# A change to a kernel

A Trainium2 kernel in raw Bass. Each change is traced through the code before it is run; then its result is given, and at the end why.

## The inputs

From the reference program:

~~~python
D_MODEL = 1024
BATCH = 1
SEQ = 256
DEPTH = 2
N_MIXERS = 2
N_GDN_LAYERS = (DEPTH + 1) // 2
N_SB_LAYERS = DEPTH // 2
GDN_HEAD_DIM = 128
GDN_QK_HEADS = D_MODEL // 128
GDN_V_HEADS = 2 * GDN_QK_HEADS
GDN_KEY_DIM = GDN_QK_HEADS * GDN_HEAD_DIM
GDN_VAL_DIM = GDN_V_HEADS * GDN_HEAD_DIM
GDN_CONV_K = 4
GDN_CONV_DIM = 2 * GDN_KEY_DIM + GDN_VAL_DIM
GDN_IN_DIM = GDN_CONV_DIM + GDN_VAL_DIM + 2 * GDN_V_HEADS
GDN_CHUNK = 64
SB_HEAD_DIM = 128
SB_HEADS = D_MODEL // SB_HEAD_DIM
SB_DIM = SB_HEADS * SB_HEAD_DIM
SB_BLOCK = 128
FF_DIM = 7 * D_MODEL // 2
N_EXPERTS = 8
TOP_K = 2
DEEPNORM_ALPHA = (2.0 * DEPTH) ** 0.25
DEEPNORM_BETA = (8.0 * DEPTH) ** -0.25
LN_EPS = 1e-5
RMS_EPS = 1e-6
kernel_name = 'hybrid_gdn_stickbreak_moe_deepnorm'
~~~

The reference program's inputs, by name, type and shape:

~~~text
x: float32 [1, 256, 1024]
gdn_w_in: float32 [1, 1024, 6176]
gdn_conv_w: float32 [1, 4, 4096]
gdn_a_log: float32 [1, 16]
gdn_dt_bias: float32 [1, 16]
gdn_norm_w: float32 [1, 128]
gdn_w_out: float32 [1, 2048, 1024]
sb_w_in: float32 [1, 1024, 3072]
sb_w_out: float32 [1, 1024, 1024]
ffn_w_gate: float32 [1, 1024, 3584]
ffn_w_up: float32 [1, 1024, 3584]
ffn_w_down: float32 [1, 3584, 1024]
moe_router: float32 [1, 1024, 8]
moe_w_gate: float32 [1, 8, 1024, 3584]
moe_w_up: float32 [1, 8, 1024, 3584]
moe_w_down: float32 [1, 8, 3584, 1024]
ln_g: float32 [2, 2, 1024]
ln_b: float32 [2, 2, 1024]
~~~

## The kernel

This version passes the check below. Parts that the changes do not touch are left out, as marked.

~~~python
from contextlib import ExitStack
import concourse.bass as bass
from concourse import mybir
ALU = mybir.AluOpType
ACT = mybir.ActivationFunctionType
AX_X = mybir.AxisListType.X
F32 = mybir.dt.float32
F32R = mybir.dt.float32r
I32 = mybir.dt.int32
ds = bass.ds
P = 128
SEQ = 256
NT = SEQ // P
D = 1024
KD = D // P
QK = 8
VH = 16
HPG = 4
QPG = HPG // 2
GROUPS = 2
# ... lines 21 to 24 left out
FF = 3584
FC = FF // 512
NE = 8
# ... lines 28 to 39 left out
A_UNITS = 24
OUT_UNITS = 8
FFN_UNITS = 6 * FC
SBIN_UNITS = 12
SBOUT_UNITS = 4
U_OUT = A_UNITS
U_FFN = U_OUT + OUT_UNITS
U_SBIN = U_FFN + FFN_UNITS
U_SBOUT = U_SBIN + SBIN_UNITS
U_MOE = U_SBOUT + SBOUT_UNITS
TURNS = VH // (GROUPS * HPG)
# ... lines 51 to 54 left out
class Stages:
    def __init__(self, sem, names, lead=False):
        self.sem = sem
        self.names = list(names)
        self.lead = len(self.names) if lead else 0
        assert len(set(self.names)) == len(self.names)
    def after(self, name, turn=0):
        return turn * len(self.names) + self.names.index(name) + 1 + self.lead
def hybrid_trunk(nc, x, gdn_w_in, gdn_conv_w, gdn_a_log, gdn_dt_bias, gdn_norm_w, gdn_w_out,
                 sb_w_in, sb_w_out, ffn_w_gate, ffn_w_up, ffn_w_down,
                 moe_router, moe_w_gate, moe_w_up, moe_w_down, ln_g, ln_b, out):
    with ExitStack() as ctx:
        def sb(name, shape, dt=F32, where=ctx):
            return where.enter_context(nc.sbuf_tensor(name, shape, dt))
        def sem(name):
            return ctx.enter_context(nc.semaphore(name))
# ... lines 71 to 73 left out
        X = sb("X", [P, NT, D])
        cst = sb("cst", [P, 7 + len(LEVELS), P])
        IDENT, LE, GT, LT, NGE, ONES, NONES = (cst[:, i, :] for i in range(7))
# ... lines 77 to 81 left out
        rw = sb("rw", [P, KD, NE])
        rwh = sb("rwh", [P, KD, NE], F32R)
        rwl = sb("rwl", [P, KD, NE], F32R)
        stats = sb("stats", [P, NT, 2, 6])
# ... lines 86 to 91 stand in the diff
        zs = sb("zs", [P, NT, VH * P], F32, gdn)
        kT = sb("kT", [P, QK, SEQ], F32, gdn)
# ... lines 94 to 101 left out
        ssq = sb("ssq", [P, 2 * QK, NT], F32, gdn)
        rsn = sb("rsn", [P, 2 * QK, NT], F32, gdn)
# ... lines 104 to 106 left out
        xT0h = sb("xT0h", [P, KD, SEQ], F32R, pa)
        xT0l = sb("xT0l", [P, KD, SEQ], F32R, pa)
# ... lines 109 to 112 left out
        E_ = sb("E_", [P, NT, HPG, P], F32, pc)
        ET = sb("ET", [P, NT, HPG, P], F32, pc)
        XB = sb("XB", [P, NT, HPG, P], F32, pc)
        DB = sb("DB", [P, NT, HPG, P], F32, pc)
        DTB = sb("DTB", [P, NT, HPG, P], F32, pc)
        CB = sb("CB", [P, NT, HPG, P], F32, pc)
# ... lines 119 to 128 left out
        oTh = sb("oTh", [P, VH, SEQ], F32R, po)
        oTl = sb("oTl", [P, VH, SEQ], F32R, po)
# ... lines 131 to 136 left out
        lnrow = sb("lnrow", [P, 2, D], F32, late)
        xTh = sb("xTh", [P, KD, SEQ], F32R, late)
        xTl = sb("xTl", [P, KD, SEQ], F32R, late)
# ... lines 140 to 167 left out
        rs = {n: sb("rs_" + n, [P, NT, 1], F32, fm) for n in
# ... lines 169 to 177 left out
        fm.close()
        raw_in = [sem(f"raw_in{i}") for i in range(RAW)]
# ... lines 180 to 186 stand in the diff
        out_done = sem("out_done")
        xt_pe, xt_hi, xt_lo = sem("xt_pe"), sem("xt_hi"), sem("xt_lo")
        A_pe = Stages(sem("A_pe"), ["t1A", "t1B", "t2A", "t2B"])
        A_act = Stages(sem("A_act"), ["preA", "c0A", "preB", "z", "siluA", "c0B", "tokA", "siluB", "tokB"], True)
        A_dve = Stages(sem("A_dve"), [f"{j}{m}{c}" for c in "AB" for j in (2, 1, 0) for m in range(4)])
        S_pe = Stages(sem("S_pe"), ["cw", "baT", "ba", "gc", "gl", "kT0", "kT1", "kT2", "kT3", "qT0", "qT1", "qT2", "qT3"])
# ... lines 193 to 199 left out
        C_pool = Stages(sem("C_pool"), ["G.0", "MB.0", "G.2", "MB.2", "MB.1", "MB.3", "G.1", "G.3"]
                        + [f"C{b}.{c}" for b in LEVELS for c in ln] + ["vb", "zn", "kd.0", "kd.1"])
        C_pe = Stages(sem("C_pe"), [f"{n}.{c}" for n in ("kk", "df", "dT", "T1") for c in ln]
                      + [f"{n}{b}.{c}" for b in inv for n in ("X", "U", "T") for c in ln if b < 64 or n != "T"]
                      + ["v0.0", "v0.1", "S.0", "O0.0", "S.1", "O0.1", "PK.0", "PQ.0", "PK.1", "PQ.1",
# ... lines 205 to 224 stand in the diff
        B_act = Stages(sem("B_act"), ["c0", "c1", "c2"], True)
        T_pe = Stages(sem("T_pe"), ["q", "k", "z", "R", "o"])
        T_act = Stages(sem("T_act"), ["q", "a", "e", "l", "p", "oh"])
        T_dve = Stages(sem("T_dve"), ["k", "sp", "m0", "m1", "mn", "n0", "n1", "ol"])
        R_pe = Stages(sem("R_pe"), ["lg", "rk"])
        R_act = Stages(sem("R_act"), ["rwh", "ex", "xh"])
# ... lines 231 to 244 left out
        def unit_hi(j):
            return w_hi[:, j % SPLIT, :]
        def unit_lo(j):
            return w_lo[:, j % SPLIT, :]
        def units(j, turn=0):
            return j + 6 * turn + 1 + CREDIT
        block = ctx.enter_context(nc.Block())
        @block.sync
        def _(sp):
            def load(j, turn, src, k):
# ... lines 255 to 261 stand in the diff
                        load(2 * c + half, i, cols(gdn_w_in[0], half, c0), 4)
            for u in range(OUT_UNITS):
                if u == 2:
                    sp.wait_ge(C_dve.sem, C_dve.after("o1.1", TURNS - 1))
# ... lines 266 to 292 left out
            sp.wait_ge(R_dve.sem, R_dve.after("ni"))
            n = sp.value_load(idi[0:1, 0:1], min_val=NE, max_val=NE + MAX_OVER)
            with sp.If(n > NE):
                with sp.Fori(NE, n) as r:
                    e = sp.value_load(idi[0:1, ds(r - (NE - 1), 1)], min_val=0, max_val=NE - 1)
# ... lines 298 to 306 stand in the diff
            pool.wait_ge(cst_step, 1)
            nc.gpsimd.affine_select(out=IDENT, in_=IDENT, compare_op=ALU.not_equal, fill=1.0, base=0, pattern=[[-1, P]],
# ... lines 309 to 345 left out
            with pool.Fori(0, TURNS) as i:
# ... lines 347 to 377 left out
                for grp in range(GROUPS):
                    pool.wait_ge(C_pe.sem, C_pe.after(f"U64.{2 * grp}", i))
                    kq = tok[:, ds(QK + 4 * i + QPG * grp, QPG), 0, :]
                    nc.gpsimd.tensor_tensor(Dc[2 * grp].rearrange("p (q r) d -> p q r d", r=2),
                                            kq.unsqueeze(2).broadcast_to([P, QPG, 2, P]),
                                            kdec[:, ds(8 * i + 4 * grp, HPG)].rearrange("p (q r) -> p q r", r=2)
# ... lines 384 to 394 stand in the diff
            act.sem_inc(A_act.sem, A_act.lead)
            act.sem_inc(B_act.sem, B_act.lead)
            act.sem_inc(C_act.sem, C_act.lead)
# ... lines 398 to 405 left out
            act.dma_start(rw[:], moe_router[0].rearrange("(k p) n -> p k n", p=P)).then_inc(small_in, 16)
            def hi(j, turn=0):
# ... lines 408 to 426 stand in the diff
            nc.scalar.activation(bah[:], baw, ACT.Copy).then_inc(S_act.sem, 1)
            nc.scalar.activation(rwh[:], rw[:], ACT.Copy).then_inc(R_act.sem, 1)
# ... lines 429 to 479 left out
            for h in range(QK):
                for t in range(NT):
                    last = nc.scalar.activation(kT[:, h, t * P:(t + 1) * P], tok[:, h, t, :], ACT.Square,
                                                accum_out=ssq[:, h, t:t + 1])
            last.then_inc(S_act.sem, 1)
            act.wait_ge(S_act.sem, S_act.after("sq"))
            act.wait_ge(S_dve.sem, S_dve.after("sq"))
# ... lines 487 to 502 left out
            with act.Fori(0, TURNS) as i:
# ... lines 504 to 510 left out
                for b in inv:
# ... lines 512 to 514 left out
                    for c in range(LANES):
                        if b < 64:
                            act.wait_ge(C_pe.sem, C_pe.after(f"T{b}.{c}", i))
                            nc.scalar.activation(flat(Dc[c]), ps[:, 4 + c, :], ACT.Copy).then_inc(C_act.sem, 1)
                for n, dst, bank in (("v0", Xc, 0), ("S", Cc, 1)):
                    for grp in range(GROUPS):
                        act.wait_ge(C_pe.sem, C_pe.after(f"{n}.{grp}", i))
                        nc.scalar.activation(flat(dst[2 * grp]), ps[:, 2 * grp + bank, :], ACT.Copy).then_inc(C_act.sem, 1)
# ... lines 523 to 546 stand in the diff
                    act.wait_ge(S["t"], n + 1)
                    nc.scalar.activation(hs[:], ps[:, g_bank:g_bank + tiles, :], ACT.Silu).then_inc(S["s"], 1)
                def hidden(n):
                    act.wait_ge(S["t"], n + 2)
                    nc.scalar.activation(hTh[:].rearrange("p t m d -> p t (m d)"), ps[:, t_bank:t_bank + tiles, :],
                                         ACT.Copy).then_inc(S["hh"], 1)
# ... lines 553 to 558 left out
                with act.Fori(0, FC - 1) as c:
# ... lines 560 to 562 left out
                    silu(done + c + 1, units(base + 5, turn + c))
                    hi(base + 9, turn + c)
                    hi(base + 10, turn + c)
# ... lines 566 to 579 stand in the diff
                for c, (bank, ahead) in enumerate(((4, (2, 3)), (6, (4,)), (0, (5, 6)))):
                    for j in ahead:
                        hi(U_SBIN + j, i)
                    act.wait_ge(unit_used, units(U_SBIN + 2 * c + 1, i))
                    nc.scalar.activation(qkv[:, :, ds(i * 1536 + c * 512, 512)], ps[:, bank:bank + 2, :], ACT.Copy)\
                      .then_inc(B_act.sem, 1)
                hi(U_SBIN + 7, i)
            for grp in range(2):
# ... lines 588 to 592 left out
                nc.scalar.activation(spl[:], spl[:], ACT.Exp, scale=-1.0).then_inc(T_act.sem, 1)
# ... lines 594 to 596 left out
                nc.scalar.activation(att[:], att[:], ACT.Exp).then_inc(T_act.sem, 1)
                act.wait_ge(T_pe.sem, T_pe.after("o", grp))
# ... lines 599 to 606 stand in the diff
            nc.scalar.activation(rs["ex"][:], rs["df"][:], ACT.Exp).then_inc(R_act.sem, 1)
            nc.scalar.activation(Xh[:], X[:], ACT.Copy).then_inc(R_act.sem, 1)
            def gathered(r):
                act.wait_ge(K_pe.sem, K_pe.after("hi", r))
                nc.scalar.activation(xeh[:].rearrange("p k s -> p (k s)"), ps[:, 5:7, :].rearrange("p b n -> p (b n)"),
                                     ACT.Copy).then_inc(K_act.sem, 1)
# ... lines 613 to 630 left out
        def _(pe):
            pe.sem_inc(unit_used, CREDIT)
            pe.sem_inc(C_pe.sem, C_pe.lead)
            for S in (dense, moe):
                pe.sem_inc(S["t"], 1)
            def split3(o, lh, ll, rh, rl, start, stop):
# ... lines 637 to 651 stand in the diff
                        for k in range(2):
                            w = slice(k * D + half * 512, k * D + half * 512 + 512)
# ... lines 654 to 672 stand in the diff
                for m in range(4):
                    for t in range(NT):
# ... lines 675 to 678 left out
            def to_tokens(c, i):
                pe.wait_ge(A_act.sem, A_act.after("silu" + "AB"[c], i))
                for t in range(NT):
                    for m in range(4):
                        last = nc.tensor.transpose(ps[:, 4 + 2 * c + t, m * P:(m + 1) * P], cacc[:, c, m, t * P:(t + 1) * P],
                                                   IDENT)
# ... lines 685 to 694 stand in the diff
                    pe.wait_ge(S_dve.sem, S_dve.after("bal"))
                    for k in range(KD):
                        last = split3(ps[0:32, 6, 0:SEQ], bah[:, k, :], bal[:, k, :], xT0h[:, k, :], xT0l[:, k, :],
# ... lines 698 to 745 left out
            with pe.Fori(0, TURNS) as i:
# ... lines 747 to 815 left out
                for grp in range(GROUPS):
                    c0 = 2 * grp
                    pe.wait_ge(C_dve.sem, C_dve.after(f"r.{grp}", i))
                    heads(c0 + 1, lambda h: DTc[c0 + 1][:, h, :], lambda h: Cc[c0 + 1][:, h, :])
                for grp in range(GROUPS):
                    c0 = 2 * grp
# ... lines 822 to 845 stand in the diff
                    wide(j + 2, turn, 0, u_banks, xh, xl)
                    wide(j + 3, turn, 1, u_banks, xh, xl)
# ... lines 848 to 851 left out
                    for t in tiles:
                        for m in range(4):
# ... lines 854 to 864 stand in the diff
                        nc.tensor.matmul(ps[:, bank + half, :], zeros[:, 0:P], zeros[:], start=True, stop=True)
                with pe.Fori(0, FC - 1) as c:
# ... lines 867 to 885 stand in the diff
                    if grp and part:
                        pe.wait_ge(T_act.sem, T_act.after("oh", 0))
# ... lines 888 to 917 left out
            pe.wait_ge(T_act.sem, T_act.after("oh", 1))
            pe.wait_ge(T_dve.sem, T_dve.after("ol", 1))
# ... lines 920 to 931 stand in the diff
            last.then_inc(R_pe.sem, 1)
            pe.wait_ge(R_dve.sem, R_dve.after("mask"))
# ... lines 934 to 952 left out
            pe.wait_ge(R_act.sem, R_act.after("xh"))
            pe.wait_ge(R_dve.sem, R_dve.after("xl"))
# ... lines 955 to 958 left out
                pe.wait_ge(K_dve.sem, K_dve.after("l0", r))
# ... lines 960 to 965 left out
                pe.wait_ge(K_act.sem, K_act.after("hi", r + 1))
                pe.wait_ge(K_dve.sem, K_dve.after("l7", r + 1))
# ... lines 968 to 975 left out
        def _(dve):
            V = nc.vector
            dve.sem_inc(lo_done, CREDIT)
            dve.sem_inc(C_dve.sem, C_dve.lead)
            dve.sem_inc(added, 1)
            for S in (dense, moe):
                dve.sem_inc(S["h"], 1)
                dve.sem_inc(S["hl"], 1)
# ... lines 984 to 1018 stand in the diff
            V.tensor_tensor(bal[:], baw, bah[:].bitcast(F32), ALU.subtract).then_inc(S_dve.sem, 1)
            dve.wait_ge(R_act.sem, R_act.after("rwh"))
            V.tensor_tensor(rwl[:], rw[:], rwh[:].bitcast(F32), ALU.subtract).then_inc(R_dve.sem, 1)
# ... lines 1022 to 1055 left out
            dve.wait_ge(S_dve.sem, S_dve.after("b1"))
# ... lines 1057 to 1062 left out
            dve.wait_ge(S_dve.sem, S_dve.after("sp"))
# ... lines 1064 to 1073 left out
            dve.wait_ge(S_act.sem, S_act.after("sd"))
            V.reciprocal(rsn[:], rsn[:]).then_inc(S_dve.sem, 1)
            dve.wait_ge(S_dve.sem, S_dve.after("rs"))
# ... lines 1077 to 1088 left out
            with dve.Fori(0, TURNS) as i:
# ... lines 1090 to 1120 left out
                def o(grp, t):
                    return tok[:, ds(16 + 8 * i + HPG * grp, HPG), t, :]
# ... lines 1123 to 1129 left out
                for grp in range(GROUPS):
                    r = Cc[2 * grp + 1]
                    dve.wait_ge(C_pe.sem, C_pe.after(f"PK.{grp}", i))
                    V.tensor_tensor(r, heads(4 + 2 * grp), per_head(beg1, grp), ALU.mult).then_inc(C_dve.sem, 1)
                for grp in range(GROUPS):
# ... lines 1135 to 1140 stand in the diff
                     .then_inc(C_dve.sem, 1)
                for grp in range(GROUPS):
# ... lines 1143 to 1171 stand in the diff
                    dve.wait_ge(S["s"], n + 2)
                    V.tensor_tensor(hs[:], hs[:], ps[:, u_bank:u_bank + tiles, :], ALU.mult).then_inc(S["h"], 1)
# ... lines 1174 to 1183 left out
                with dve.Fori(0, FC - 1) as c:
                    for j in (6, 7, 8, 9):
                        lo(base + j, turn + c)
                    hidden(done + c + 1, units(base + 7, turn + c))
                    lo(base + 10, turn + c)
# ... lines 1189 to 1201 stand in the diff
            for grp in range(2):
                for_diag = LT.unsqueeze(1).broadcast_to([P, 4, P])
# ... lines 1204 to 1208 left out
                dve.wait_ge(T_dve.sem, T_dve.after("sp", grp))
# ... lines 1210 to 1214 left out
                for w in (slice(0, P), slice(SEQ, 384)):
                    V.tensor_tensor(att[:, :, w], att[:, :, w], for_diag, ALU.mult).then_inc(T_dve.sem, 1)
                dve.wait_ge(T_act.sem, T_act.after("oh", grp))
                V.tensor_tensor(aTl[:, 4 * grp:4 * grp + 4, :], ps[:, 4:8, 0:SEQ],
# ... lines 1219 to 1227 stand in the diff
            def experts(v):
                return v.broadcast_to([P, NT, NE])
# ... lines 1230 to 1282 left out
            dve.wait_ge(R_act.sem, R_act.after("xh"))
            step("xl", V.tensor_tensor(Xl[:], X[:], Xh[:].bitcast(F32), ALU.subtract))
# ... lines 1285 to 1290 left out
                dve.wait_ge(K_pe.sem, K_pe.after("lo", r))
# ... lines 1292 to 1296 left out
            with dve.Fori(0, n) as r:
# ... lines 1298 to 1307 left out
                for t in range(NT):
                    V.scalar_tensor_tensor(out=X[:, t], in0=ps[:, 4 + 2 * t:6 + 2 * t, :].rearrange("p b n -> p (b n)"),
# ... lines 1310 to 1316 stand in the diff
    import numpy as np
    import concourse.bacc as bacc
# ... lines 1319 to 1329 left out
~~~

## The check

Each version is built for the chip and then run in the instruction-level simulator with its race detector on. The run must end, and the outputs must be finite and agree with the reference within bounds. A version can fail by a data race, a semaphore race, a deadlock, NaN or inf, wrong values, a read of memory that it has not written, or a refusal by the build. The simulator fills memory that was never written with NaN and refuses most reads of bytes that still belong to an earlier tile. The race detector takes semaphore waits and drains, with what follows from them, as order. Queue order serves between TensorE's matmuls and transposes, except in the row-tile case below; on another engine it does not order a compute instruction's write after an earlier compute instruction's read, whatever the distance. It also counts as data races, when nothing orders them, two engines on one PSUM bank and 32-partition quadrant, reads included; two matmuls from different row tiles of one tiling mode into one bank and quadrant; and two Pool instructions in which different Q7 cores both read or both write the same 16 partitions, the cores being counted from each operand's start partition. A wait on an engine's compute instruction covers its earlier compute instructions. Most reads of SBUF or PSUM bytes last written under another tensor's name are refused, padding included.

## Change 1, to the kernel above

~~~diff
--- before.py
+++ after.py
@@ -86,6 +86,7 @@
         mv = sb("mv", [P, NT, 2])
         sdev = sb("sdev", [P, NT, 1])
         rstd = sb("rstd", [P, NT, 1])
+        warm = sb("warm", [P, 4, 1])
         ps = ctx.enter_context(nc.psum_tensor("ps", [P, 8, 512], F32))
         gdn = ExitStack()
         tok = sb("tok", [P, 32, NT, P], F32, gdn)
@@ -180,7 +181,7 @@
         hi_done = sem("hi_done")
         lo_done = sem("lo_done")
         unit_used = sem("unit_used")
-        x_in = sem("x_in")
+        x_in = [sem(f"x_in{t}") for t in range(NT)]
         small_in = sem("small_in")
         cst_step = sem("cst_step")
         ln_in = sem("ln_in")
@@ -205,20 +206,22 @@
                          "v1.0", "v1.1", "AV.0", "AV.1"], True)
         C_act = Stages(sem("C_act"), ["cq"] + [f"{n}.{c}" for n in ("e", "eT") for c in ln]
                        + [f"{n}{b}.{c}" for b in inv for n in ("x", "d") for c in ln if b < 64 or n != "d"]
-                       + [f"{n}.{g}" for n in ("v0s", "Ss", "v1s") for g in range(GROUPS)], True)
+                       + [f"{n}.{g}" for n in ("v0s", "Ss", "v1s", "sq1") for g in range(GROUPS)], True)
         C_dve = Stages(sem("C_dve"), ["ck"] + [f"{n}.{c}" for c in ln for n in ("L1", "L")]
                        + [f"A1.{c}" for c in ln] + [f"{n}.{c}" for c in ln for n in ("d1", "dt1")]
                        + [f"u2.{c}" for c in ln] + [f"A.{c}" for c in ln]
                        + [f"u{b}.{c}" for b in inv[1:] for c in ln]
-                       + [f"{n}.{g}" for n in ("o0", "r1", "r", "o1a", "o1") for g in range(GROUPS)], True)
+                       + [f"{n}.{g}" for n in ("o0", "r1", "r", "sq0", "ss0", "o1a", "o1") for g in range(GROUPS)], True)
         O_pe, O_act, O_dve, O_pool = (Stages(sem(n), s) for n, s in (
-            ("O_pe", [f"t{q}" for q in range(8)]),
-            ("O_act", ["sq", "sd"] + [f"h{q}" for q in range(8)]),
-            ("O_dve", ["sq", "rs", "n", "z"] + [f"l{q}" for q in range(8)]),
+            ("O_pe", [f"t{c}" for c in range(8)]),
+            ("O_act", ["sd"] + [f"h{c}" for c in range(8)]),
+            ("O_dve", ["rs", "g0", "g1", "l0", "g2", "l1", "g3", "l2", "g4", "l3", "g5", "l4", "l5", "l6", "l7"]),
             ("O_pool", ["n", "z"])))
-        ln_dve = [Stages(sem(f"ln_dve{k}"), [f"{n}{t}" for t in range(NT) for n in ("r", "sa", "sb", "ag") if n != "r" or k < 3]
-                         + [f"{n}{t}" for t in range(NT) for n in ("rc", "n", "g", "b")]) for k in range(4)]
+        ln_dve = [Stages(sem(f"ln_dve{k}"), [n for n in ("r0", "sa0", "sb0", "ag0", "r1", "rc0", "g0", "b0",
+                                                         "sa1", "sb1", "ag1", "rc1", "g1", "b1") if n[0] != "r" or n[1] == "c" or k < 3])
+                  for k in range(4)]
         ln_act = [Stages(sem(f"ln_act{k}"), ["sd0", "sd1"]) for k in range(4)]
+        y_done = sem("y_done")
         names = ("t", "s", "hh", "h", "hl")
         dense = {n: sem("dense_" + n) for n in names}
         moe = {n: sem("moe_" + n) for n in names}
@@ -255,7 +258,8 @@
                 sp.wait_ge(lo_done, units(j - RAW, turn))
                 sp.dma_start(raw[:, j % RAW, :].rearrange("p (k n) -> p k n", k=k), src)\
                   .then_inc(raw_in[j % RAW], 16)
-            sp.dma_start(X[:], x[0].rearrange("(t p) d -> p t d", p=P)).then_inc(x_in, 16)
+            for t in range(NT):
+                sp.dma_start(X[:, t], x[0, t * P:(t + 1) * P, :]).then_inc(x_in[t], 16)
             with sp.Fori(0, 4) as i:
                 for c, c0 in enumerate((i * 1024, i * 1024 + 512, i * 512 + Z0)):
                     for half in range(2):
@@ -298,9 +302,10 @@
                     expert(FC * r, e)
             for half in range(2):
                 load(U_MOE + half, FC * n, cols(wg_all, half, 0), 4)
-            sp.wait_ge(ln_dve[3].sem, ln_dve[3].after("b1"))
-            sp.dma_start(out[0].rearrange("(t p) d -> p t d", p=P), X[:]).then_inc(out_done, 16)
-            sp.wait_ge(out_done, 16)
+            for t in range(NT):
+                sp.wait_ge(ln_dve[3].sem, ln_dve[3].after(f"b{t}"))
+                sp.dma_start(out[0, t * P:(t + 1) * P, :], X[:, t]).then_inc(out_done, 16)
+            sp.wait_ge(out_done, 16 * NT)
         @block.gpsimd
         def _(pool):
             nc.gpsimd.memset(IDENT, 0.0).then_inc(cst_step, 1)
@@ -384,11 +389,11 @@
                                             .unsqueeze(3).broadcast_to([P, QPG, 2, P]), ALU.mult).then_inc(C_pool.sem, 1)
             pool.wait_ge(O_dve.sem, O_dve.after("rs"))
             pool.wait_ge(C_pool.sem, C_pool.after("zn", TURNS - 1))
-            o1 = tok[:, 16:32, 1, :]
-            nc.gpsimd.tensor_tensor(o1, o1, rsn[:, :, 1].unsqueeze(2).broadcast_to([P, VH, P]), ALU.mult)\
+            v = tok[:, 28:32]
+            nc.gpsimd.tensor_tensor(v, v, rsn[:, 12:16].unsqueeze(3).broadcast_to([P, 4, NT, P]), ALU.mult)\
               .then_inc(O_pool.sem, 1)
             pool.wait_ge(O_pool.sem, O_pool.after("n"))
-            nc.gpsimd.tensor_tensor(o1, o1, zs[:, 1, :].rearrange("p (h d) -> p h d", d=P), ALU.mult)\
+            nc.gpsimd.tensor_tensor(v, v, zs[:, :, 12 * P:].rearrange("p t (h d) -> p h t d", d=P), ALU.mult)\
               .then_inc(O_pool.sem, 1)
         @block.scalar
         def _(act):
@@ -408,19 +413,24 @@
                 act.wait_ge(raw_in[j % RAW], 16 * (turn + j // RAW + 1))
                 act.wait_ge(unit_used, units(j - SPLIT, turn))
                 nc.scalar.activation(unit_hi(j), raw[:, j % RAW, :], ACT.Copy).then_inc(hi_done, 1)
-            def transposed(k, th, bank):
-                for q in range(4):
-                    act.wait_ge(xt_pe, 4 * k + q + 1)
-                    nc.scalar.activation(th[:, 2 * q:2 * q + 2, :].rearrange("p a b -> p (a b)"), ps[:, bank + q, :],
+            def transposed(k, t, th, bank):
+                for half in range(2):
+                    act.wait_ge(xt_pe, 4 * k + 2 * t + half + 1)
+                    nc.scalar.activation(th[:, 4 * half:4 * half + 4, t * P:(t + 1) * P],
+                                         ps[:, bank + 2 * t + half, :].rearrange("p (k s) -> p k s", s=P),
                                          ACT.Copy).then_inc(xt_hi, 1)
-            def layer_norm(k):
+            def layer_norm(k, th=None, bank=None):
+                nc.scalar.activation(warm[:, k], rw[:, 0, 0:1], ACT.Sqrt, scale=0.0)
                 for t in range(NT):
                     act.wait_ge(ln_dve[k].sem, ln_dve[k].after(f"ag{t}"))
                     nc.scalar.activation(sdev[:, t], mv[:, t, 1:2], ACT.Sqrt, bias=LN_EPS).then_inc(ln_act[k].sem, 1)
+                    if th is not None:
+                        transposed(k + 1, t, th, bank)
             def load_ln(k):
                 act.dma_start(lnrow[:, 0, :], ln_g[k // 2, k % 2].partition_broadcast(P)).then_inc(ln_in, 16)
                 act.dma_start(lnrow[:, 1, :], ln_b[k // 2, k % 2].partition_broadcast(P)).then_inc(ln_in, 16)
-            transposed(0, xT0h, 0)
+            for t in range(NT):
+                transposed(0, t, xT0h, 4)
             hi(0)
             hi(1)
             act.wait_ge(small_in, SMALL)
@@ -523,24 +533,27 @@
                 for grp in range(GROUPS):
                     act.wait_ge(C_pe.sem, C_pe.after(f"v1.{grp}", i))
                     nc.scalar.activation(flat(Xc[2 * grp + 1]), ps[:, 2 * grp + 1, :], ACT.Copy).then_inc(C_act.sem, 1)
-            act.wait_ge(C_dve.sem, C_dve.after("o1.1", TURNS - 1))
-            act.wait_ge(C_pe.sem, C_pe.after("AV.1", TURNS - 1))
-            for h in range(VH):
-                last = nc.scalar.activation((XB, DB)[h // 8][:, (h // 4) % 2, h % 4, :], tok[:, 16 + h, 1, :], ACT.Square,
-                                            accum_out=ssq[:, h, 1:2])
-            last.then_inc(O_act.sem, 1)
-            act.wait_ge(O_act.sem, O_act.after("sq"))
-            act.wait_ge(O_dve.sem, O_dve.after("sq"))
+                for grp, scratch in enumerate((E_[:, 1], CB[:, 0])):
+                    act.wait_ge(C_dve.sem, C_dve.after(f"o1.{grp}", i))
+                    for h in range(HPG):
+                        n = 8 * i + HPG * grp + h
+                        last = nc.scalar.activation(scratch[:, h, :], tok[:, ds(16 + n, 1), 1, :]
+                                                    .rearrange("p a d -> p (a d)"), ACT.Square,
+                                                    accum_out=ssq[:, ds(n, 1), 1:2].rearrange("p a b -> p (a b)"))
+                    last.then_inc(C_act.sem, 1)
+            act.wait_ge(C_dve.sem, C_dve.after("ss0.1", TURNS - 1))
+            act.wait_ge(C_act.sem, C_act.after("sq1.1", TURNS - 1))
             nc.scalar.activation(rsn[:], ssq[:], ACT.Sqrt, scale=1.0 / P, bias=RMS_EPS).then_inc(O_act.sem, 1)
-            for q in range(8):
-                act.wait_ge(O_pe.sem, O_pe.after(f"t{q}"))
-                nc.scalar.activation(oTh[:, 2 * q:2 * q + 2, :].rearrange("p a b -> p (a b)"), ps[:, q, :], ACT.Copy)\
+            for c in range(8):
+                if c > 3:
+                    hi(U_OUT + c - 2)
+                act.wait_ge(O_pe.sem, O_pe.after(f"t{c}"))
+                nc.scalar.activation(oTh[:, 2 * c:2 * c + 2, :].rearrange("p a b -> p (a b)"), ps[:, 4 + c % 4, :], ACT.Copy)\
                   .then_inc(O_act.sem, 1)
-            act.wait_ge(O_pe.sem, O_pe.after("t7"))
             load_ln(0)
-            for u in range(OUT_UNITS):
-                hi(U_OUT + 2 + u)
-            layer_norm(0)
+            for u in range(6, OUT_UNITS + 2):
+                hi(U_OUT + u)
+            layer_norm(0, xTh, 4)
             def ffn(base, turn, S, done, tiles, g_bank, t_bank, hs, hTh):
                 def silu(n, gate):
                     act.wait_ge(unit_used, gate)
@@ -566,14 +579,12 @@
                     hi(base + 11, turn + c)
                     hidden(done + c + 1)
                 return turn + FC - 1
-            transposed(1, xTh, 4)
             act.wait_ge(ln_dve[0].sem, ln_dve[0].after("b1"))
             load_ln(1)
             end = ffn(U_FFN, 0, dense, 0, NT, 0, 2, hs0, hTh0)
             hi(U_FFN + 6, end)
             hi(U_FFN + 7, end)
-            layer_norm(1)
-            transposed(2, xTh, 0)
+            layer_norm(1, xTh, 0)
             act.wait_ge(ln_dve[1].sem, ln_dve[1].after("b1"))
             load_ln(2)
             with act.Fori(0, 2) as i:
@@ -599,8 +610,7 @@
                 nc.scalar.activation(aTh[:, 4 * grp:4 * grp + 4, :], ps[:, 4:8, 0:SEQ], ACT.Copy).then_inc(T_act.sem, 1)
             for u in range(SBOUT_UNITS):
                 hi(U_SBOUT + 2 + u)
-            layer_norm(2)
-            transposed(3, xTh, 4)
+            layer_norm(2, xTh, 4)
             act.wait_ge(ln_dve[2].sem, ln_dve[2].after("b1"))
             load_ln(3)
             act.wait_ge(R_dve.sem, R_dve.after("df"))
@@ -637,15 +647,27 @@
                 nc.tensor.matmul(o, lh, rh, start=start, stop=False, skip_group_check=True)
                 nc.tensor.matmul(o, lh, rl, start=False, stop=False, skip_group_check=True)
                 return nc.tensor.matmul(o, ll, rh, start=False, stop=stop, skip_group_check=True)
+            def wide_tile(j, half, bank, t, xh, xl):
+                for k in range(4):
+                    kk, w = half * 4 + k, slice(k * 512, (k + 1) * 512)
+                    last = split3(ps[:, bank, :], xh[:, kk, t * P:(t + 1) * P], xl[:, kk, t * P:(t + 1) * P],
+                                  unit_hi(j)[:, w], unit_lo(j)[:, w], kk == 0, kk == KD - 1)
+                return last
             def wide(j, turn, half, banks, xh, xl):
                 pe.wait_ge(lo_done, units(j, turn))
                 for t, bank in enumerate(banks):
-                    for k in range(4):
-                        kk, w = half * 4 + k, slice(k * 512, (k + 1) * 512)
-                        last = split3(ps[:, bank, :], xh[:, kk, t * P:(t + 1) * P], xl[:, kk, t * P:(t + 1) * P],
-                                      unit_hi(j)[:, w], unit_lo(j)[:, w], kk == 0, kk == KD - 1)
+                    last = wide_tile(j, half, bank, t, xh, xl)
                 return last.then_inc(unit_used, 1)
-            def deep(j, turn, banks, lhs, start, stop):
+            def wide_first(j, k, banks, xh, xl):
+                for t, bank in enumerate(banks):
+                    for half in range(2):
+                        pe.wait_ge(xt_lo, 4 * k + 2 * t + half + 1)
+                        if t == 0:
+                            pe.wait_ge(lo_done, units(j + half))
+                        last = wide_tile(j + half, half, bank, t, xh, xl)
+                        if t == NT - 1:
+                            last.then_inc(unit_used, 1)
+            def deep(j, turn, banks, lhs, start, stop, final=False):
                 pe.wait_ge(lo_done, units(j, turn))
                 for t, bank in enumerate(banks):
                     for half in range(2):
@@ -654,19 +676,19 @@
                             lh, ll = lhs(t, k)
                             last = split3(ps[:, bank + half, :], lh, ll, unit_hi(j)[:, w], unit_lo(j)[:, w],
                                           start and k == 0, stop and k == 1)
+                    if final and t == 0:
+                        last.then_inc(y_done, 1)
                 return last.then_inc(unit_used, 1)
-            def transpose_x(bank):
-                for q in range(4):
-                    for k in range(2):
-                        for t in range(NT):
-                            c = (2 * q + k) * P
-                            last = nc.tensor.transpose(ps[:, bank + q, k * SEQ + t * P:k * SEQ + t * P + P],
-                                                       X[:, t, c:c + P], IDENT)
-                    last.then_inc(xt_pe, 1)
+            def transpose_x(bank, complete):
+                for t in range(NT):
+                    pe.wait_ge(*complete(t))
+                    for half in range(2):
+                        for k in range(4):
+                            c = (4 * half + k) * P
+                            last = nc.tensor.transpose(ps[:, bank + 2 * t + half, k * P:(k + 1) * P], X[:, t, c:c + P], IDENT)
+                        last.then_inc(xt_pe, 1)
             pe.wait_ge(cst_step, CST_IDENT)
-            pe.wait_ge(x_in, 16)
-            transpose_x(0)
-            pe.wait_ge(xt_lo, 4)
+            transpose_x(4, lambda t: (x_in[t], 16))
             def to_channels(c, i):
                 pe.wait_ge(A_act.sem, A_act.after("pre" + "AB"[c], i))
                 pe.wait_ge(A_act.sem, A_act.after("tok" + "AB"[c], i - 1))
@@ -685,10 +707,12 @@
                 last.then_inc(A_pe.sem, 1)
             def project(i, first=False):
                 pe.wait_ge(A_act.sem, A_act.after("z", i - 1))
-                wide(0, i, 0, (0, 1), xT0h, xT0l)
-                if not first:
+                if first:
+                    wide_first(0, 0, (0, 1), xT0h, xT0l)
+                else:
+                    wide(0, i, 0, (0, 1), xT0h, xT0l)
                     to_tokens(0, i - 1)
-                wide(1, i, 1, (0, 1), xT0h, xT0l)
+                    wide(1, i, 1, (0, 1), xT0h, xT0l)
                 if first:
                     pe.wait_ge(small_in, SMALL)
                     nc.tensor.transpose(ps[:, 5, 0:P], cwr, IDENT).then_inc(S_pe.sem, 1)
@@ -822,24 +846,34 @@
                     pe.wait_ge(C_act.sem, C_act.after(f"v1s.{grp}", i))
                     heads(c0, lambda h: ETc[c0 + 1][:, h, :], lambda h: Xc[c0 + 1][:, h, :])
             pe.wait_ge(C_dve.sem, C_dve.after("o1.1", TURNS - 1))
-            pe.wait_ge(O_dve.sem, O_dve.after("z"))
-            pe.wait_ge(O_pool.sem, O_pool.after("z"))
-            for c in range(8):
-                for h in range(2):
-                    for t in range(NT):
-                        o = h * SEQ + t * P
-                        last = nc.tensor.transpose(ps[:, c, o:o + P], tok[:, 16 + 2 * c + h, t, :], IDENT)
-                last.then_inc(O_pe.sem, 1)
-            pe.wait_ge(O_dve.sem, O_dve.after("l7"))
-            for u in range(OUT_UNITS):
-                deep(U_OUT + u, 0, (0, 2), lambda t, k: (oTh[:, 2 * u + k, t * P:(t + 1) * P],
-                                                         oTl[:, 2 * u + k, t * P:(t + 1) * P]), u == 0, u == OUT_UNITS - 1)
+            for c in range(8 + 3):
+                if c < 8:
+                    if c < 6:
+                        pe.wait_ge(O_dve.sem, O_dve.after(f"g{c}"))
+                    else:
+                        pe.wait_ge(O_pool.sem, O_pool.after("z"))
+                    if c > 3:
+                        pe.wait_ge(O_dve.sem, O_dve.after(f"l{c - 4}"))
+                    for h in range(2):
+                        for t in range(NT):
+                            o = h * SEQ + t * P
+                            last = nc.tensor.transpose(ps[:, 4 + c % 4, o:o + P], tok[:, 16 + 2 * c + h, t, :], IDENT)
+                    last.then_inc(O_pe.sem, 1)
+                u = c - 3
+                if u >= 0:
+                    pe.wait_ge(O_dve.sem, O_dve.after(f"l{u}"))
+                    deep(U_OUT + u, 0, (0, 2), lambda t, k: (oTh[:, 2 * u + k, t * P:(t + 1) * P],
+                                                             oTl[:, 2 * u + k, t * P:(t + 1) * P]),
+                         u == 0, u == OUT_UNITS - 1, u == OUT_UNITS - 1)
             def ffn(base, turn, S, done, xh, xl, hs, hTh, hTl, g_banks, u_banks, t_banks, y_banks, before_last=None):
                 tiles = range(len(g_banks))
                 def chunk(j, turn, n, down):
                     pe.wait_ge(S["s"], n + 1)
-                    wide(j, turn, 0, g_banks, xh, xl)
-                    wide(j + 1, turn, 1, g_banks, xh, xl)
+                    if len(tiles) == NT and not down:
+                        wide_first(j, 1, g_banks, xh, xl)
+                    else:
+                        wide(j, turn, 0, g_banks, xh, xl)
+                        wide(j + 1, turn, 1, g_banks, xh, xl)
                     pe.wait_ge(S["h"], n + 1)
                     if u_banks == t_banks:
                         pe.wait_ge(S["hl"], n + 1)
@@ -854,11 +888,12 @@
                             last = nc.tensor.transpose(ps[:, t_banks[t], m * P:(m + 1) * P], hs[:, t, m * P:(m + 1) * P],
                                                        IDENT)
                     last.then_inc(S["t"], 1)
-                def down_units(j, turn, n):
+                def down_units(j, turn, n, final=False):
                     pe.wait_ge(S["hl"], n + 1)
                     for half in range(2):
                         deep(j + half, turn, y_banks,
-                             lambda t, k: (hTh[:, t, 2 * half + k, :], hTl[:, t, 2 * half + k, :]), False, False)
+                             lambda t, k: (hTh[:, t, 2 * half + k, :], hTl[:, t, 2 * half + k, :]), False, False,
+                             final and half == 1)
                 chunk(base, turn, done, False)
                 for bank in y_banks:
                     for half in range(2):
@@ -867,19 +902,21 @@
                     chunk(base + 4, turn + c, done + c + 1, True)
                 if before_last:
                     before_last()
-                down_units(base + 4, turn + FC - 1, done + FC)
-            pe.wait_ge(ln_dve[0].sem, ln_dve[0].after("b1"))
-            transpose_x(4)
-            pe.wait_ge(xt_lo, 8)
+                down_units(base + 4, turn + FC - 1, done + FC, len(tiles) == NT)
+            def normalized(k):
+                return lambda t: (ln_dve[k].sem, ln_dve[k].after(f"b{t}"))
+            transpose_x(4, normalized(0))
             ffn(U_FFN, 0, dense, 0, xTh, xTl, hs0, hTh0, hTl0, (0, 1), (2, 3), (2, 3), (4, 6))
-            pe.wait_ge(ln_dve[1].sem, ln_dve[1].after("b1"))
-            transpose_x(0)
-            pe.wait_ge(xt_lo, 12)
-            with pe.Fori(0, 2) as i:
+            transpose_x(0, normalized(1))
+            wide_first(U_SBIN, 2, (4, 5), xTh, xTl)
+            def sb_chunks(i, first):
                 for c, bank in enumerate((4, 6, 0)):
-                    pe.wait_ge(B_act.sem, B_act.after(f"c{c}", i - 1))
-                    wide(U_SBIN + 2 * c, i, 0, (bank, bank + 1), xTh, xTl)
-                    wide(U_SBIN + 2 * c + 1, i, 1, (bank, bank + 1), xTh, xTl)
+                    if c >= first:
+                        pe.wait_ge(B_act.sem, B_act.after(f"c{c}", i - 1))
+                        wide(U_SBIN + 2 * c, i, 0, (bank, bank + 1), xTh, xTl)
+                        wide(U_SBIN + 2 * c + 1, i, 1, (bank, bank + 1), xTh, xTl)
+            sb_chunks(0, 1)
+            sb_chunks(1, 0)
             pe.wait_ge(B_act.sem, B_act.after("c2", 1))
             for grp in range(2):
                 for part, b0 in ((0, 0), (1, 4)):
@@ -920,12 +957,11 @@
             for u in range(SBOUT_UNITS):
                 deep(U_SBOUT + u, 0, (0, 2), lambda t, k: (aTh[:, 2 * u + k, t * P:(t + 1) * P],
                                                            aTl[:, 2 * u + k, t * P:(t + 1) * P]),
-                     u == 0, u == SBOUT_UNITS - 1)
-            pe.wait_ge(ln_dve[2].sem, ln_dve[2].after("b1"))
-            transpose_x(4)
-            pe.wait_ge(xt_lo, 16)
+                     u == 0, u == SBOUT_UNITS - 1, u == SBOUT_UNITS - 1)
+            transpose_x(4, normalized(2))
             pe.wait_ge(R_dve.sem, R_dve.after("rwl"))
             for t in range(NT):
+                pe.wait_ge(xt_lo, 12 + 2 * (t + 1))
                 for k in range(KD):
                     last = split3(ps[:, 0, t * NE:(t + 1) * NE], xTh[:, k, t * P:(t + 1) * P], xTl[:, k, t * P:(t + 1) * P],
                                   rwh[:, k, :], rwl[:, k, :], k == 0, k == KD - 1)
@@ -984,35 +1020,51 @@
             def lo(j, turn=0):
                 dve.wait_ge(hi_done, j + 6 * turn + 1)
                 V.tensor_tensor(unit_lo(j), raw[:, j % RAW, :], unit_hi(j).bitcast(F32), ALU.subtract).then_inc(lo_done, 1)
-            def transposed(k, th, tl, bank):
-                for q in range(4):
-                    dve.wait_ge(xt_hi, 4 * k + q + 1)
-                    v = slice(2 * q, 2 * q + 2)
-                    V.tensor_tensor(tl[:, v, :].rearrange("p a b -> p (a b)"), ps[:, bank + q, :],
-                                    th[:, v, :].rearrange("p a b -> p (a b)").bitcast(F32), ALU.subtract).then_inc(xt_lo, 1)
-            def layer_norm(k, y_bank):
+            def transposed(k, t, th, tl, bank):
+                for half in range(2):
+                    dve.wait_ge(xt_hi, 4 * k + 2 * t + half + 1)
+                    v = (slice(None), slice(4 * half, 4 * half + 4), slice(t * P, (t + 1) * P))
+                    V.tensor_tensor(tl[v], ps[:, bank + 2 * t + half, :].rearrange("p (k s) -> p k s", s=P),
+                                    th[v].bitcast(F32), ALU.subtract).then_inc(xt_lo, 1)
+            def layer_norm(k, y_bank, y_unit, th=None, tl=None, bank=None):
                 L, A = ln_dve[k], ln_act[k]
-                for t in range(NT):
+                def residual(t):
                     if y_bank is not None:
+                        if t == 0:
+                            dve.wait_ge(y_done, k + 1)
+                        else:
+                            dve.wait_ge(unit_used, units(y_unit))
                         V.scalar_tensor_tensor(out=X[:, t], in0=X[:, t], scalar=ALPHA,
                                                in1=ps[:, y_bank + 2 * t:y_bank + 2 * t + 2, :].rearrange("p b n -> p (b n)"),
                                                op0=ALU.mult, op1=ALU.add).then_inc(L.sem, 1)
+                def statistics(t):
+                    if y_bank is not None:
                         dve.wait_ge(L.sem, L.after(f"r{t}"))
                     for h in range(2):
                         V.bn_stats(stats[:, t, h, :], X[:, t, h * 512:(h + 1) * 512]).then_inc(L.sem, 1)
                     dve.wait_ge(L.sem, L.after(f"sb{t}"))
                     V.bn_aggr(mv[:, t, :], stats[:, t]).then_inc(L.sem, 1)
-                dve.wait_ge(ln_in, 32 * (k + 1))
-                for t in range(NT):
+                def scaled(t):
                     dve.wait_ge(A.sem, A.after(f"sd{t}"))
                     V.reciprocal(rstd[:, t], sdev[:, t]).then_inc(L.sem, 1)
-                    dve.wait_ge(L.sem, L.after(f"rc{t}"))
-                    V.tensor_scalar(X[:, t], X[:, t], mv[:, t, 0:1], rstd[:, t], ALU.subtract, ALU.mult).then_inc(L.sem, 1)
-                    dve.wait_ge(L.sem, L.after(f"n{t}"))
-                    V.tensor_tensor(X[:, t], X[:, t], lnrow[:, 0, :], ALU.mult).then_inc(L.sem, 1)
+                    V.scalar_tensor_tensor(out=X[:, t], in0=X[:, t], scalar=mv[:, t, 0:1], in1=lnrow[:, 0, :],
+                                           op0=ALU.subtract, op1=ALU.mult).then_inc(L.sem, 1)
                     dve.wait_ge(L.sem, L.after(f"g{t}"))
-                    V.tensor_tensor(X[:, t], X[:, t], lnrow[:, 1, :], ALU.add).then_inc(L.sem, 1)
-            transposed(0, xT0h, xT0l, 0)
+                    V.scalar_tensor_tensor(out=X[:, t], in0=X[:, t], scalar=rstd[:, t], in1=lnrow[:, 1, :],
+                                           op0=ALU.mult, op1=ALU.add).then_inc(L.sem, 1)
+                residual(0)
+                statistics(0)
+                residual(1)
+                dve.wait_ge(ln_in, 32 * (k + 1))
+                scaled(0)
+                statistics(1)
+                if th is not None:
+                    transposed(k + 1, 0, th, tl, bank)
+                scaled(1)
+                if th is not None:
+                    transposed(k + 1, 1, th, tl, bank)
+            for t in range(NT):
+                transposed(0, t, xT0h, xT0l, 4)
             lo(0)
             lo(1)
             dve.wait_ge(S_act.sem, S_act.after("bah"))
@@ -1135,6 +1187,12 @@
                     r = Cc[2 * grp + 1]
                     dve.wait_ge(C_dve.sem, C_dve.after(f"r1.{grp}", i))
                     V.tensor_tensor(r, o(grp, 1), r, ALU.subtract).then_inc(C_dve.sem, 1)
+                for grp, scratch in enumerate((E_[:, 0], DTB[:, 0])):
+                    dve.wait_ge(C_dve.sem, C_dve.after(f"o0.{grp}", i))
+                    V.tensor_tensor(scratch, o(grp, 0), o(grp, 0), ALU.mult).then_inc(C_dve.sem, 1)
+                for grp, scratch in enumerate((E_[:, 0], DTB[:, 0])):
+                    dve.wait_ge(C_dve.sem, C_dve.after(f"sq0.{grp}", i))
+                    V.tensor_reduce(ssq[:, ds(8 * i + HPG * grp, HPG), 0], scratch, AX_X, ALU.add).then_inc(C_dve.sem, 1)
                 for grp in range(GROUPS):
                     dve.wait_ge(C_pe.sem, C_pe.after(f"v1.{grp}", i))
                     V.tensor_tensor(Cc[2 * grp + 1], heads(5 + 2 * grp), per_head(eg1, grp), ALU.mult)\
@@ -1143,29 +1201,30 @@
                     dve.wait_ge(C_pe.sem, C_pe.after(f"AV.{grp}", i))
                     dve.wait_ge(C_dve.sem, C_dve.after(f"o1a.{grp}", i))
                     V.tensor_tensor(o(grp, 1), Cc[2 * grp + 1], heads(2 * grp), ALU.add).then_inc(C_dve.sem, 1)
-            dve.wait_ge(C_dve.sem, C_dve.after("o1.1", TURNS - 1))
-            for h in range(VH):
-                v = tok[:, 16 + h, 0, :]
-                last = V.tensor_tensor_reduce((E_, ET)[h // 8][:, (h // 4) % 2, h % 4, :], v, v, 1.0, 0.0, ALU.mult, ALU.add,
-                                              ssq[:, h, 0:1])
-            last.then_inc(O_dve.sem, 1)
             dve.wait_ge(O_act.sem, O_act.after("sd"))
             V.reciprocal(rsn[:], rsn[:]).then_inc(O_dve.sem, 1)
             dve.wait_ge(O_dve.sem, O_dve.after("rs"))
             dve.wait_ge(C_pool.sem, C_pool.after("zn", TURNS - 1))
-            o0 = tok[:, 16:32, 0, :]
-            V.tensor_tensor(o0, o0, rsn[:, :, 0].unsqueeze(2).broadcast_to([P, VH, P]), ALU.mult).then_inc(O_dve.sem, 1)
-            dve.wait_ge(O_dve.sem, O_dve.after("n"))
-            V.tensor_tensor(o0, o0, zs[:, 0, :].rearrange("p (h d) -> p h d", d=P), ALU.mult).then_inc(O_dve.sem, 1)
+            def gated(c):
+                for h in (2 * c, 2 * c + 1):
+                    for t in range(NT):
+                        v = tok[:, 16 + h, t, :]
+                        last = V.scalar_tensor_tensor(out=v, in0=v, scalar=rsn[:, h, t:t + 1], in1=zs[:, t, h * P:(h + 1) * P],
+                                                      op0=ALU.mult, op1=ALU.mult)
+                last.then_inc(O_dve.sem, 1)
+            gated(0)
             for c in range(8):
+                if c + 1 < 6:
+                    gated(c + 1)
+                if c > 3:
+                    lo(U_OUT + c - 2)
                 dve.wait_ge(O_act.sem, O_act.after(f"h{c}"))
                 v = slice(2 * c, 2 * c + 2)
-                V.tensor_tensor(oTl[:, v, :].rearrange("p a b -> p (a b)"), ps[:, c, :],
+                V.tensor_tensor(oTl[:, v, :].rearrange("p a b -> p (a b)"), ps[:, 4 + c % 4, :],
                                 oTh[:, v, :].rearrange("p a b -> p (a b)").bitcast(F32), ALU.subtract).then_inc(O_dve.sem, 1)
-            for u in range(OUT_UNITS):
-                lo(U_OUT + 2 + u)
-            dve.wait_ge(unit_used, units(U_OUT + OUT_UNITS - 1))
-            layer_norm(0, 0)
+            for u in range(6, OUT_UNITS + 2):
+                lo(U_OUT + u)
+            layer_norm(0, 0, U_OUT + OUT_UNITS - 1, xTh, xTl, 4)
             def ffn(base, turn, S, done, tiles, u_bank, t_bank, hs, hTh, hTl):
                 def hidden(n, up):
                     dve.wait_ge(unit_used, up)
@@ -1189,13 +1248,10 @@
                     lo(base + 11, turn + c)
                     hidden_lo(done + c + 1)
                 return turn + FC - 1
-            transposed(1, xTh, xTl, 4)
             end = ffn(U_FFN, 0, dense, 0, NT, 2, 2, hs0, hTh0, hTl0)
             lo(U_FFN + 6, end)
             lo(U_FFN + 7, end)
-            dve.wait_ge(unit_used, units(U_FFN + FFN_UNITS - 1))
-            layer_norm(1, 4)
-            transposed(2, xTh, xTl, 0)
+            layer_norm(1, 4, U_FFN + FFN_UNITS - 1, xTh, xTl, 0)
             with dve.Fori(0, 2) as i:
                 for j in range(2, 8):
                     lo(U_SBIN + j, i)
@@ -1219,9 +1275,7 @@
                                 aTh[:, 4 * grp:4 * grp + 4, :].bitcast(F32), ALU.subtract).then_inc(T_dve.sem, 1)
             for u in range(SBOUT_UNITS):
                 lo(U_SBOUT + 2 + u)
-            dve.wait_ge(unit_used, units(U_SBOUT + SBOUT_UNITS - 1))
-            layer_norm(2, 0)
-            transposed(3, xTh, xTl, 4)
+            layer_norm(2, 0, U_SBOUT + SBOUT_UNITS - 1, xTh, xTl, 4)
             def step(name, ins):
                 ins.then_inc(R_dve.sem, 1)
                 dve.wait_ge(R_dve.sem, R_dve.after(name))
@@ -1310,7 +1364,7 @@
                                            scalar=gates[:, t, ds(r, 1)], in1=X[:, t], op0=ALU.mult, op1=ALU.add)\
                      .then_inc(added, 1)
             dve.wait_ge(added, NT * n + 1)
-            layer_norm(3, None)
+            layer_norm(3, None, None)
 _INS = ["x", "gdn_w_in", "gdn_conv_w", "gdn_a_log", "gdn_dt_bias", "gdn_norm_w", "gdn_w_out", "sb_w_in", "sb_w_out",
         "ffn_w_gate", "ffn_w_up", "ffn_w_down", "moe_router", "moe_w_gate", "moe_w_up", "moe_w_down", "ln_g", "ln_b"]
 def kernel(**inputs):
~~~

### Trace

1. The hunks, in order.
- `warm` is added, 16 B per partition. `x_in` becomes a list of two.
- `C_act` gains `sq1`, and `C_dve` gains `sq0` and `ss0`. The O stages and `ln_dve` are renamed, and `y_done` is new.
- The X load and the output store are split by t.
- Pool's gate takes heads 12-15, both tiles.
- Act: `transposed` goes by tile, `layer_norm` contains it, and the squares move into the turn loop with scratch `E_[:,1]` and `CB[:,0]`. `hi` is interleaved with the `oTh` copies, which use banks 4-7.
- PE: `wide_tile`, `wide_first` and `final` are new, and `transpose_x` goes by tile. The output projection is pipelined by 3. SBIN's first chunk is peeled.
- DVE: the layer norm is reordered and fused. Scratch is `E_[:,0]` and `DTB[:,0]`, and `gated` does heads 0-11.

2. X load and first projection. PE waits `(x_in[t], 16)` and transposes tile 0 into banks 4,5 and tile 1 into 6,7, so `xt_pe` reaches 4. Act waits 2t+half+1 = 1..4 and DVE waits `xt_hi` 1..4. `wide_first(0, 0, (0, 1), ...)` waits `xt_lo` 1,2 for bank 0 and 3,4 for bank 1, matching the halves read (kk 0-3, then 4-7). `lo_done` for units 0 and 1 is waited at t=0. DVE runs `lo(0)` and `lo(1)` after both `transposed` calls, which need only the transposes PE has already issued, so no cycle forms. The later transpose into bank 5 follows `xt_lo` 4, when Act and DVE have left the bank.

3. Does `wide_first` count units correctly? The increments come at t=1, one per half, in unit order, after the last read of each unit. The totals are the same two.

4. C stage order. DVE emits r1, r, sq0.0, sq0.1, ss0.0, ss0.1, o1a, o1. The list says `("o0", "r1", "r", "sq0", "ss0", "o1a", "o1")` with g inside, which agrees. Act appends sq1.0 and sq1.1 after v1s, one increment per group. The credits follow through `C_act.lead`, which is computed from the list.

5. Squares. For i=0, grp=1, h=3, n=7: tok index 23, ssq column 7. For i=1, grp=1, h=3, n=15: tok 31, ssq 15. DVE's reduce takes [P,4,P] to ssq[:, 4 heads, 0]. For i=0 these are columns 0-3 and 4-7; for i=1, 8-11 and 12-15. All 32 values are written. Act's earlier read of `ssq` for the q/k norm is ordered before its write, because Act waits `o1`, which DVE emits after its wait on `S_act.after("sd")`.

6. Scratch hazards. Is `E_[:, 0]` rewritten next turn while DVE still reads it? Act waits `o1.0` in this turn, which lies after ss0.1, so any later Act write is ordered. `CB[:, 0]` and `DTB[:, 0]` look like lane 0 of C and DT. Group 0's S would be read by PE before AV.1, and `o1.1` waits AV.1; DT of lane 0 would be read by v0.0, before o0.1. The lane tables and the first writers of the next turn are left out. A next-turn write by Pool that is not ordered after Act's sq1 would race. The Pool C stages seem to depend on L, which needs this turn's Act `e`, issued after sq1, but that is inferred and remains a risk.

7. Gate. Act waits ss0.1 and its own sq1.1 before the square root, so rsn sees completed ssq. DVE waits `sd`, which follows o1.1, so the in-place tok writes in `gated` are ordered after the squares' reads and DVE's own writes. The `zn` wait remains. Pool's operand is tok[:, 28:32], [P,4,NT,P]; rsn[:, 12:16] broadcasts to it and zs is rearranged "p h t d", the same shape. DVE does heads 0-11 (c 0..5), so heads are split without overlap.

8. O order. DVE emission: rs, g0, then g1 l0, g2 l1, g3 l2, g4 l3, g5 l4, l5, l6, l7. The list is identical. PE waits g for c<6 and Pool `z` for 6 and 7. Bank 4+c%4 is reused at c=4 after l0, and DVE's l0 waited h0, so both readers are finished.

9. Does the interleaved `hi` deadlock? SPLIT is left out; take the tight value 2. At c=4 Act's `hi(U_OUT+2)` needs unit U_OUT used. PE does that at c=3 after l0, and t3 precedes it, so Act's h3 is already fed. At c=5, U_OUT+3 needs deep 1, done by PE at c=4. PE's deep 2 at c=5 needs lo(U_OUT+2), which DVE does at c=4 before h4. At c=7, `hi(U_OUT+5)` needs deep 3, done at c=6. The tail range(6, 10) gives units 6..9, so the set 2..9 is unchanged. No cycle.

10. Banks of the projection. Deep 0 writes banks 0-3 while the transposes use 4-7. The C-phase readers of 0-3 end by o1.1, which PE waits for. `oTh` may alias pc scratch; its first write waits t0, then g0, then `sd`, which covers ss0.1 and sq1.1. Pool may still be gating, but it touches tok, zs and rsn. `po` cannot sit over tok 16-31, since the old code already wrote oTh while PE read them. The stack closings are left out.

11. `y_done` and the layer norm. Increments come from U_OUT's last unit, dense's final half and SBOUT's last, which gives 1, 2, 3; DVE waits k+1. PE continues on the other tile's banks (2,3 or 6,7), so residual(0) shares no bank with it. residual(1) waits `unit_used` of the last unit. The MoE copy appears to have one tile (xeh fills two banks as 8×128), so `len(tiles) == NT` is false there.

12. Order in `ln_dve`: r0, sa0, sb0, ag0, r1, rc0, g0, b0, sa1, sb1, ag1, rc1, g1, b1. DVE emits exactly this; for k=3 the filter drops only r0 and r1. The reciprocal has no own wait, but the wait on g covers rc, which is earlier. The Trainium skill's VectorE page says the DRAIN does not make a same-engine read-after-write safe; here each dependent read has a wait (r, sb, sd, g). (X−mean)·g, then ·rstd + b, is the same formula.

13. Cross-engine cycle? Act: sd0, copies of tile 0 (need b0), then ag1. DVE: b0, ag1, then `transposed` tile 0. ag1 does not wait on Act's copies. It closes.

14. Next consumers. After `transpose_x(4, normalized(0))`, dense writes banks 0,1, read by residual(0) before b0; 2,3 were read by r1, also before b0. Zeroing banks 4-7 follows `xt_lo` 8. For k=1 the transposes use 0-3; SBIN's peel writes 4,5 after b1, with waits 9..12. Chunks 1 and 2 follow, then turn 1. Router waits 14 and 16. Each count fits 4 per norm.

15. `warm` reads `rw`, loaded before `SMALL` was waited; scale 0 gives sqrt(0). The output store waits b0 and b1, then 32, so both full counts are needed.

16. All printed counts, banks and orders agree. The riskiest new access is Act's scratch in `CB[:, 0]`, closed at its start by the wait on `C_dve.after(f"o1.{grp}", i)`; its next-turn writer is unseen. A data race there is the leading alternative. The forecast is a pass.

Verdict before the run: it passes the check (chance of passing: 77 in 100).

### Result

The version passed the check.

## Why change 1 passed

A near version failed with a semaphore race:

~~~text
SemaphoreRace: PE (I-2064) waits for semaphore $109 x_in >= 16, which can be met by SP (I-52) (incremented it to 16) and also by SP (I-53) (incremented it to 32): on hardware the wait may pass after either.
~~~

From that version to this one (the hunks that bear on the fault; 5 others are left out):

~~~diff
--- before.py
+++ after.py
@@ -182,5 +182,5 @@
         lo_done = sem("lo_done")
         unit_used = sem("unit_used")
-        x_in = sem("x_in")
+        x_in = [sem(f"x_in{t}") for t in range(NT)]
         small_in = sem("small_in")
         cst_step = sem("cst_step")
@@ -260,5 +260,5 @@
                   .then_inc(raw_in[j % RAW], 16)
             for t in range(NT):
-                sp.dma_start(X[:, t], x[0, t * P:(t + 1) * P, :]).then_inc(x_in, 16)
+                sp.dma_start(X[:, t], x[0, t * P:(t + 1) * P, :]).then_inc(x_in[t], 16)
             with sp.Fori(0, 4) as i:
                 for c, c0 in enumerate((i * 1024, i * 1024 + 512, i * 512 + Z0)):
@@ -680,7 +680,7 @@
                         last.then_inc(y_done, 1)
                 return last.then_inc(unit_used, 1)
-            def transpose_x(bank, sem, value):
+            def transpose_x(bank, complete):
                 for t in range(NT):
-                    pe.wait_ge(sem, value(t))
+                    pe.wait_ge(*complete(t))
                     for half in range(2):
                         for k in range(4):
@@ -689,5 +689,5 @@
                         last.then_inc(xt_pe, 1)
             pe.wait_ge(cst_step, CST_IDENT)
-            transpose_x(4, x_in, lambda t: 16 * (t + 1))
+            transpose_x(4, lambda t: (x_in[t], 16))
             def to_channels(c, i):
                 pe.wait_ge(A_act.sem, A_act.after("pre" + "AB"[c], i))
~~~

The place most easily broken is the split load of `X`. SP now issues two DMAs with no wait between them, and PE starts on tile 0 before tile 1 need have landed. What keeps this right is `x_in = [sem(f"x_in{t}") for t in range(NT)]` with `.then_inc(x_in[t], 16)` and `transpose_x(4, lambda t: (x_in[t], 16))`: each semaphore has one DMA, so 16 has one meaning.

The near version put both DMAs on one `x_in` and waited `16 * (t + 1)`. The message names that pair: PE's wait for 16 can be met by SP (I-52) or by SP (I-53). The deciding rule is the message's. The Trainium skill's DMA page supports it: two DMAs in flight on one semaphore can fill each other's count, so a threshold can pass before the earlier data has landed.

The 5 hunks left out are not shown, so what else the near version does differently cannot be read here; its message speaks only of `x_in`. In this version the reduce waits `sq0` and the square root waits `ss0.1`. The output store still shares `out_done` between two DMAs, but only the full `16 * NT` is waited for.

On a chip. No chip run of this version is shown, and a pass in the simulator leaves that open.

The trace in hindsight. The forecast was right. Step 2 decided it by matching `(x_in[t], 16)` to each tile, though it did not say why two semaphores are needed rather than one; step 15 closed `out_done` by its full count.

Step 10 is right about "which PE waits for": PE's wait `C_dve.after("o1.1", TURNS - 1)` covers DVE's reads of banks 0-3. Act's last printed read, for v1s, is covered too, by PE's own earlier `v1s` wait, which the step does not mention.

Step 15 says `rw` was "loaded before `SMALL` was waited"; that agrees with the printed order on Act.

Steps 6, 9, 10 and 11 rested on left-out lines: the scratch's next-turn writers, SPLIT, the stack closings, the MoE call. For this run the pass settles the scratch doubt of step 6 and the aliasing doubt of step 10 in the simulator only.

To carry over. When one load is split into several DMAs that are in flight together and a consumer waits for the first alone, check that each DMA has its own semaphore; a shared one serves where only the full total is waited for.
